# A change to a kernel

A Trainium2 kernel in raw Bass. Each change is traced through the code before it is run; then its result is given, and at the end why.

## The inputs

From the reference program:

~~~python
D_MODEL = 1024
BATCH = 1
SEQ = 512
DEPTH = 1
N_MEM = 256
ROPE_THETA = 500000.0
Q_BLOCK = 128
NEG_INF = -1e30
LN_EPS = 1e-5
RMS_EPS = 1e-6
DIFF_HEADS = 4
DIFF_QK_DIM = 64
DIFF_V_DIM = 128
DIFF_ROT_DIM = DIFF_QK_DIM // 4
MLA_HEADS = 4
MLA_Q_RANK = 256
MLA_KV_RANK = 128
MLA_NOPE_DIM = 128
MLA_ROPE_DIM = 64
MLA_V_DIM = 128
MIX_WIDTH = DIFF_HEADS * DIFF_V_DIM + MLA_HEADS * MLA_V_DIM
DIFF_Q_COLS = DIFF_HEADS * 2 * DIFF_QK_DIM
DIFF_K_COLS = DIFF_HEADS * 2 * DIFF_QK_DIM
DIFF_V_COLS = DIFF_HEADS * DIFF_V_DIM
IN_COLS = DIFF_Q_COLS + DIFF_K_COLS + DIFF_V_COLS + MLA_Q_RANK + MLA_KV_RANK + MLA_ROPE_DIM
IN_SPLITS = (DIFF_Q_COLS,
             DIFF_Q_COLS + DIFF_K_COLS,
             DIFF_Q_COLS + DIFF_K_COLS + DIFF_V_COLS,
             DIFF_Q_COLS + DIFF_K_COLS + DIFF_V_COLS + MLA_Q_RANK,
             DIFF_Q_COLS + DIFF_K_COLS + DIFF_V_COLS + MLA_Q_RANK + MLA_KV_RANK)
MEM_HEADS = 4
MEM_HEAD_DIM = 128
N_EXPERTS = 64
TOP_K = 8
~~~

The reference program's inputs, by name, type and shape:

~~~text
x: float32 [1, 512, 1024]
mem: float32 [1, 256, 1024]
positions: int32 [1, 512]
w_in: float32 [1, 1024, 1984]
lam_q1: float32 [1, 64]
lam_k1: float32 [1, 64]
lam_q2: float32 [1, 64]
lam_k2: float32 [1, 64]
diff_subln_g: float32 [1, 128]
mla_q_norm_g: float32 [1, 256]
mla_w_uq: float32 [1, 256, 768]
mla_kv_norm_g: float32 [1, 128]
mla_w_ukv: float32 [1, 128, 1024]
mla_out_norm_g: float32 [1, 128]
w_o: float32 [1, 1024, 1024]
ln1_g: float32 [1, 1024]
ln1_b: float32 [1, 1024]
mem_w_q: float32 [1, 1024, 512]
mem_w_k: float32 [1, 1024, 512]
mem_w_v: float32 [1, 1024, 512]
mem_w_o: float32 [1, 512, 1024]
ln2_g: float32 [1, 1024]
ln2_b: float32 [1, 1024]
router_w: float32 [1, 1024, 64]
router_bias: float32 [1, 64]
exp_w_gate: float32 [1, 64, 1024, 256]
exp_w_up: float32 [1, 64, 1024, 256]
exp_w_down: float32 [1, 64, 256, 1024]
sh_w_gate: float32 [1, 1024, 256]
sh_w_up: float32 [1, 1024, 256]
sh_w_down: float32 [1, 256, 1024]
ln3_g: float32 [1, 1024]
ln3_b: float32 [1, 1024]
~~~

## The kernel

This version passes the check below. Parts that the changes do not touch are left out, as marked.

~~~python
import math
from contextlib import ExitStack
import concourse.bass as bass
import numpy as np
from concourse import mybir
F32 = mybir.dt.float32
BF16 = mybir.dt.bfloat16
I32 = mybir.dt.int32
U32 = mybir.dt.uint32
ALU = mybir.AluOpType
ACT = mybir.ActivationFunctionType
AX = mybir.AxisListType
P = 128
# ... lines 14 to 17 left out
N_MEM = 256
IN_COLS = 1984
LAT = 1536
# ... lines 21 to 31 left out
TOP_K = 8
# ... lines 33 to 36 left out
RMS_EPS = 1e-6
SCALE_D = QK_D ** -0.5
SCALE_M = (NOPE + ROPE) ** -0.5
SCALE_X = 128 ** -0.5
# ... lines 41 to 43 left out
MEM_AT = tuple(k + at for k in range(6) for at in (0.2, 0.5))
# ... lines 45 to 98 left out
def build(nc, x, mem, positions, w_in, lam_q1, lam_k1, lam_q2, lam_k2, diff_subln_g, mla_q_norm_g,
# ... lines 100 to 105 left out
    with ctx:
# ... lines 107 to 112 left out
        AT = sb("act_transposed", [P, NC, SEQ])
        W = sb("weights", [P, 8192])
        PR = sb("proj", [P, NT, IN_COLS])
# ... lines 116 to 138 left out
        MS = sb("max_sum", [P, 4, 16])
# ... lines 140 to 160 left out
        banks = [ctx.enter_context(nc.psum_tensor(f"bank{i}", [P, 512], F32)) for i in range(8)]
# ... lines 162 to 195 left out
        O = [AT[:, :, (1 + i) * P:(2 + i) * P] for i in range(2)]
# ... lines 197 to 201 left out
        OC = PR[:, :, LAT:LAT + P]
        SQ = PR[:, 3, LAT + 192:LAT + 192 + P]
# ... lines 204 to 265 left out
        dve_step, act_step = sem("dve_step"), sem("act_step")
# ... lines 267 to 272 left out
        scores_done, negmax_ready, exp_done, mixed_p = (
            sem("scores_done"), sem("negmax_ready"), sem("exp_done"), sem("mixed_p"))
        pt_done, pt_copied, o_done, o_copied = sem("pt_done"), sem("pt_copied"), sem("o_done"), sem("o_copied")
        o_normed = sem("o_normed")
        aux_done, aux_act, aux_dve = sem("projection_done"), sem("projection_copied_act"), sem("projection_copied_dve")
# ... lines 278 to 304 left out
        diag_ready, summed = sem("diagonal_ready"), sem("choices_summed")
        added, centred, out_stored = sem("choices_added"), sem("rows_centred"), sem("out_stored")
        merged, mean_ready, squared = sem("rows_merged"), sem("row_mean_ready"), sem("row_squares_summed")
        ln3_pool, scaled = sem("ln3_done_by_pool"), sem("rows_scaled")
        FRONT = ([("xT", t, h) for t in range(2) for h in range(2)]
                 + [("proj", n, 0) for n in range(4)]
                 + [("proj", n, t) for t in range(1, NT) for n in range(4)]
                 + [("kmem", 0)]
                 + [("cqT", 0), ("cqT", 1), ("ckvT",), ("kpT",)]
                 + [("qkT", c) for c in range(8)]
                 + [("qp", t) for t in range(NT)]
                 + [("qn", h) for h in range(HD)] + [("kn", h) for h in range(HD)]
                 + [("vm", t) for t in range(NT)]
                 + [("qpT", 0), ("qpT", 1)])
        AT_GROUP = {g: j for j, g in enumerate(FRONT)}
        def on_dve(j):
            return j % 2 == 1 or FRONT[j][0] in ("qp", "cqT")
        def copied(eng, j):
            same = on_dve(j)
            n = sum(on_dve(i) == same for i in range(j + 1))
            eng.wait_ge(grp_dve if same else grp_act, n)
        timed = sorted([(8.0 * t + k, ("dm"[k % 2], t, k // 2)) for t in range(NT) for k in range(8)]
                       + [(8 * t + XU + k, ("x", t, k)) for t in range(NT) for k in range(4)])
        UNITS = [unit for _, unit in timed]
        UNIT = {unit: u for u, unit in enumerate(UNITS)}
# ... lines 330 to 336 stand in the diff
            EVENTS += [(b + 8.6, "norm_heads", t), (b + OUT0 + 1.1, "ln1_half", t), (b + LN1A, "ln1_stats", t),
                       (b + LN1Z, "ln1_z", t), (OUT2_AT[t][0] + 0.1, "ln2_half", t), (OUT2_AT[t][2], "ln2_stats", t)]
            EVENTS += [(b + HTA + 0.2 + 0.3 * i, "ln1_affine", (t, i)) for i in range(4)]
            if t < NT - 1:
                EVENTS += [(OUT2_AT[t][3], "ln2_z", t)]
                EVENTS += [(OUT2_AT[t][3] + 0.2 + 0.3 * i, "ln2_affine", (t, i)) for i in range(4)]
            else:
                EVENTS += [(OUT2_AT[t][2] + 0.05, "ln2_rows", t), (OUT2_AT[t][3], "ln2_bias", t)]
            for at, job, part in ([(b + 9.5, ("mixT", t, g), None) for g in range(2)]
                                  + [(b + OUT0 + i * 2 + k, ("out", t, i), k) for i in range(2) for k in range(2)]
                                  + [(b + HTA, ("hT", t, g), None) for g in range(2)]
                                  + [(b + QCA + 0.5 * k, ("qc", t), k) for k in range(2)]
                                  + [(b + M2T, ("mix2T", t), None)]
                                  + [(OUT2_AT[t][i], ("out2", t, i), None) for i in range(2)]
                                  + [(H2T_AT[t], ("h2T", t, g), None) for g in range(2)]):
                EVENTS.append((at, "aux", (job, part)))
        EVENTS += [(LOGITS_AT[k], "aux", (("logits", k), None)) for k in range(2)]
# ... lines 354 to 360 stand in the diff
        JOBS = [e[2][0] for e in EVENTS if e[1] == "aux" and last_part(*e[2])]
        JOB = {job: j for j, job in enumerate(JOBS)}
        assert [e[2][0] for e in EVENTS if e[1] == "aux" and e[2][1] in (None, 0)] == JOBS
        def job_on_dve(job):
            return job[0] in ("out", "out2") or (job[0] in ("hT", "h2T") and job[2] == 1)
        def job_copied(eng, job):
            j, same = JOB[job], job_on_dve(job)
            n = sum(job_on_dve(i) == same for i in JOBS[:j + 1])
            eng.wait_ge(aux_dve if same else aux_act, n)
        POW, col = {}, 0
        asks = [("lat", t) for t in range(NT)]
        for _, what, arg in EVENTS:
            if what == "values" and arg[0] == "m" and arg[2] == HD - 1:
                asks.append(("mix", arg[1]))
            elif what in ("ln1_stats", "ln2_stats"):
                asks.append((what[:3], arg))
        asks += [("ln3", t) for t in range(NT)]
        for name in asks:
            width = {"lat": 2, "mix": 8}.get(name[0], 1)
            POW[name] = (len(POW), col, width)
            col += width
        SHIFTS = [name for name in POW if name[0] == "ln1" or name[0] == "ln2" and name[1] < NT - 1]
        def shift(name):
            at = 2 + 4 * (name[0] == "ln2")
            return SHIFTS.index(name), MV[:, at:at + 1]
# ... lines 386 to 388 left out
        STEP0, s = [], 0
        for kind, _, _ in UNITS:
            STEP0.append(s)
            s += 2 if kind == "d" else 1
        UNIT_OF_STEP = [u for u, (k, _, _) in enumerate(UNITS) for _ in range(2 if k == "d" else 1)]
        def steps(u):
            return range(STEP0[u], STEP0[u] + (2 if UNITS[u][0] == "d" else 1))
        def keys(u):
            kind, t, _ = UNITS[u]
            return N_MEM if kind == "x" else (t + 1) * P
        def front_dest(eng, j, copy):
            g = FRONT[j]
            bank = banks[j % 8]
            four = bank[:, :].rearrange("p (c n) -> p c n", c=4)
            if g[0] == "xT":
                copy(AT[:, 4 * g[2]:4 * g[2] + 4, g[1] * P:(g[1] + 1) * P], four, None)
            elif g[0] == "proj":
                c0, w = BLOCKS[g[1]]
                copy(PR[:, g[2], c0:c0 + w], bank[:, 0:w], None)
            elif g[0] == "cqT":
                copy(CQT[:, g[1], :], bank[:, :], gcol[:, g[1]:g[1] + 1])
            elif g[0] == "ckvT":
                copy(CKVT, bank[:, :], gcol[:, 2:3])
            elif g[0] == "kpT":
                copy(KPT, bank[:, :], None)
            elif g[0] == "qkT":
                copy((QDT if g[1] < 4 else KDT)[:, g[1] % 4, :], bank[:, :], None)
            elif g[0] == "kmem":
                copy(KMT[:, 2 * g[1]:2 * g[1] + 2, :], bank[:, :].rearrange("p (h n) -> p h n", h=2), None)
            elif g[0] == "qn":
                copy(QNT[:, g[1], :], bank[:, :], None)
            elif g[0] == "kn":
                copy(KNT[:, g[1], :], bank[:, :], None)
            elif g[0] == "vm":
# ... lines 423 to 428 stand in the diff
            return k * N_LAST + LAST_ITEM0
        def lag(b):
            return 1 if b == 0 else 2
        def ring(b):
            return b % 3
        def last_ring(b):
            return (LAST_ITEM0 + b) % 3
        def ring_uses(k, b):
            return b // 3
        def last_uses(k, b):
            return k * (N_LAST // 3) + (LAST_ITEM0 + b) // 3
        block = ctx.enter_context(nc.Block())
        def gate_weights(eng, b, e):
            if b == BESIDE:
                eng.dma_start(BESIDE_GATE, exp_w_gate[0, e, :, :].rearrange("e (p c) n -> (e p) c n", c=NC)
                              ).then_inc(gate_in[b], 16)
                return
            eng.dma_start(SLOTS[b][0][:, 0, :, :], exp_w_gate[0, e, :, :].rearrange("e (p c) n -> (e p) c n", c=NC)
                          ).then_inc(gate_in[b], 16)
        def up_weights(eng, b, e):
            if b == BESIDE:
                for i, at in enumerate((slice(0, 6), slice(6, NC))):
                    eng.dma_start(BESIDE_UP[i], exp_w_up[0, e, :, :].rearrange("e (p c) n -> (e p) c n", c=NC)[:, at, :]
                                  ).then_inc(up_in[b], 16)
# ... lines 453 to 462 left out
        def _(sp):
# ... lines 464 to 467 left out
            def quarters(dst, src, s):
                for q in range(4):
                    sp.dma_start(dst[32 * q:32 * q + 32, :].rearrange("i (g n) -> i g n", g=4),
# ... lines 471 to 476 left out
            for w, dst in ((mem_w_k, WK), (mem_w_v, WV)):
                sp.dma_start(dst, w[0, :, :].rearrange("(p c) n -> p c n", c=NC)).then_inc(wkv_in, 16)
# ... lines 479 to 489 left out
            sp.wait_ge(aux_done, JOB[("kmem", 1)] + 1)
            sp.dma_start(WO[:, 0:4, :], out_rows[:, 0:4, :]).then_inc(wo_in[0], 16)
            sp.wait_ge(aux_done, JOB[("vmem", 1)] + 1)
# ... lines 493 to 497 left out
            sp.wait_ge(o_done, UNIT[("m", NT - 1, HD - 1)] + 1)
# ... lines 499 to 502 left out
            sp.wait_ge(aux_done, JOB[("out", NT - 1, 1)] + 1)
# ... lines 504 to 507 left out
            sp.wait_ge(aux_done, JOB[("out2", NT - 1, 1)] + 1)
# ... lines 509 to 524 left out
            sp.wait_ge(aux_done, JOB[("logits", 1)] + 1)
# ... lines 526 to 621 left out
        def _(pool):
# ... lines 623 to 658 left out
            def powers(names):
                for name in names:
                    n, cols = power(name)
                    pool.wait_ge(pow_asked, n + 1)
                    pool.tensor_tensor(cols, cols, half[:, 0:cols.shape[1]], ALU.pow).then_inc(pow_done, 1)
# ... lines 664 to 685 left out
            def ln_power(name):
                powers([name])
                if name in SHIFTS:
                    n, cols = power(name)
                    i, nm = shift(name)
                    pool.wait_ge(pow_done, n + 1)
                    pool.tensor_tensor(nm, nm, cols, ALU.mult).then_inc(shift_ready, 1)
# ... lines 693 to 701 left out
            for _, what, arg in EVENTS:
                if what == "values" and arg[0] == "m" and arg[2] == HD - 1:
                    powers([("mix", arg[1])])
                elif what in ("ln1_stats", "ln2_stats"):
                    ln_power((what[:3], arg))
                elif what in ("ln1_affine", "ln2_affine"):
                    t, i = arg
                    if i == 0 and what == "ln1_affine":
                        pool.wait_ge(aux_done, JOB[("hT", t, 1)] + 1)
# ... lines 711 to 715 left out
                    if what == "ln1_affine":
# ... lines 717 to 721 left out
            pool.wait_ge(aux_done, JOB[("out2", NT - 1, 1)] + 1)
# ... lines 723 to 739 left out
            def gather(col, p):
                if isinstance(col, int):
                    at = [lists[:, g, col:col + 1] for g in range(4)]
                else:
# ... lines 744 to 747 left out
                    at = [idx_col[:, p, g:g + 1] for g in range(4)]
                for g in range(4):
                    pool.indirect_dma_start(
                        out=XG[p][:, g * 256:(g + 1) * 256], out_offset=None,
                        in_=h2_rows.rearrange("t (q d) -> (t q) d", q=4),
                        in_offset=bass.IndirectOffsetOnAxis(ap=at[g], axis=0),
                        bounds_check=last_quarter, oob_is_err=False).then_inc(xg_in[p], 16)
            def scatter(s, col, p):
                pool.wait_ge(y_act, s + 2)
                pool.wait_ge(y_dve, s + 2)
                if isinstance(col, int):
                    at = choices[:, col:col + 1]
                else:
# ... lines 761 to 763 left out
                    at = to_col[:, p:p + 1]
                pool.indirect_dma_start(
                    out=y_rows, out_offset=bass.IndirectOffsetOnAxis(ap=at, axis=0),
# ... lines 767 to 778 left out
            def stretch(s, n, at):
                for b in range(n):
                    turned(s + b, isinstance(s, int) and s + b == 0)
                    gather(s + (b + 3), at(b))
                    if b:
                        scatter(s + (b - 1), s + (b - 1), at(b - 1))
                scatter(s + (n - 1), s + (n - 1), at(n - 1))
# ... lines 786 to 812 left out
        def _(act):
# ... lines 814 to 827 left out
            def copy(dst, src, s, scale=1.0):
                act.activation(dst, src, ACT.Copy, scale=scale).then_inc(s, 1)
            def drain_group(j):
                act.wait_ge(grp_done, j + 1)
                front_dest(act, j, lambda dst, src, g: copy(dst, src, grp_act, 1.0 if g is None else g))
            def lam():
                act.wait_ge(lam_dots, 1)
                act.activation(lam_sc[:, 2:4], lam_sc[:, 0:2], ACT.Exp).then_inc(lam_exps, 1)
            for j in range(len(FRONT)):
                if not on_dve(j):
                    drain_group(j)
                if FRONT[j] == ("xT", 1, 0):
                    small_loads()
                if FRONT[j] == ("proj", 2, 1):
                    act.wait_ge(range_ready, 1)
                    act.activation(sinT[:, :, :], sinT[:, :, :], ACT.Sin).then_inc(trig_ready, 1)
                    act.activation(cosT[:, :, :], cosT[:, :, :], ACT.Sin).then_inc(trig_ready, 1)
                    lam()
            def exps(u):
                kind = UNITS[u][0]
                n = keys(u)
                scale = {"d": SCALE_D, "m": SCALE_M, "x": SCALE_X}[kind]
                for s in steps(u):
                    act.wait_ge(negmax_ready, s + 1)
                    if s >= 4:
                        act.wait_ge(pt_done, UNIT_OF_STEP[s - 4] + 1)
                    act.activation(PB[s % 4][:, 0:n], banks[s % 4][:, 0:n], ACT.Exp,
                                   bias=MS[:, 1, s % 16:s % 16 + 1], scale=scale,
                                   accum_out=MS[:, 2, s % 16:s % 16 + 1]).then_inc(exp_done, 1)
            def pt_copy(u):
                act.wait_ge(pt_done, u + 1)
                if u >= 2:
                    act.wait_ge(o_done, u - 1)
                copy(PTB[u % 2][:, 0:keys(u)], banks[4][:, 0:keys(u)], pt_copied)
            def copy_job(job):
                j = JOB[job]
                act.wait_ge(aux_done, j + 1)
                v = banks[6 + j % 2][:, :].rearrange("p (c n) -> p c n", c=4)
                if job[0] == "mixT":
                    g = job[2]
                    copy(MIXT[:, 4 * g:4 * g + 4, :], v, aux_act, gcol[:, 5 - g:6 - g])
                elif job[0] == "hT":
                    act.wait_ge(ln1_col_in, 32)
                    for c in range(4):
                        last = act.activation(H1T[:, c, :], v[:, c, :], ACT.Identity, bias=ln1_col[:, 1, c:c + 1],
                                              scale=ln1_col[:, 0, c:c + 1])
                    last.then_inc(aux_act, 1)
                elif job[0] == "qc":
                    copy(QCT, v, aux_act)
                elif job[0] == "mix2T":
                    copy(OCT, v, aux_act)
                elif job[0] == "kmem":
                    copy(KMT[:, 2 * job[1]:2 * job[1] + 2, :], banks[6 + j % 2][:, :].rearrange("p (h n) -> p h n", h=2),
                         aux_act)
                elif job[0] == "vmem":
                    copy(VM[:, job[1], :], banks[6 + j % 2][:, :], aux_act)
                elif job[0] == "logits":
                    t0, n = (0, NT - 1) if job[1] == 0 else (NT - 1, 1)
                    act.activation(SC[:, t0:t0 + n, :], banks[6 + j % 2][:, 0:n * N_EXP]
                                   .rearrange("p (t e) -> p t e", t=n), ACT.Sigmoid).then_inc(aux_act, 1)
                else:
                    copy(AT[:, 0:4, job[1] * P:(job[1] + 1) * P], v, aux_act)
            def normalise(name, t, done):
                n, cols = power((name, t))
                i, nm = shift((name, t))
                act.wait_ge(shift_ready, i + 1)
                act.activation(X[:, t, :], X[:, t, :], ACT.Identity, bias=nm, scale=cols).then_inc(done, 1)
            act.wait_ge(gains_ready, 1)
            for _, what, arg in EVENTS:
                if what == "ln1_z":
# ... lines 898 to 904 stand in the diff
                elif what == "aux" and last_part(*arg) and not job_on_dve(arg[0]):
                    copy_job(arg[0])
            def silu(q, b, ago=2):
                act.wait_ge(gu_done, q + 1)
                if not isinstance(q, int) or q >= 2:
                    act.wait_ge(h_ready, q + (1 - ago))
                act.activation(SG[b % 2], banks[b % 2][:, 0:F_EXP], ACT.Silu).then_inc(silu_done, 1)
            def ht_copy(q, b, ago=2):
                act.wait_ge(ht_done, q + 1)
                if not isinstance(q, int) or q >= 2:
                    act.wait_ge(down_done, q + (1 - ago))
                copy(HT[b % 2], banks[7][:, 0:256].rearrange("p (c n) -> p c n", c=2), ht_copied)
            def y_copy(s, b, p, uses):
                act.wait_ge(down_done, s + (b + NT + 1))
                if not isinstance(uses, int) or uses:
                    act.wait_ge(y_free[p], uses * 16)
                copy(Y[p][:, 0:512], y_banks(b)[0][:, :], y_act)
            for q in range(NT):
                silu(q, q)
                ht_copy(q, q)
            act.wait_ge(first_turned, 1)
            for i, bank in enumerate((banks[6], banks[0])):
                copy(XGT[0][:, 4 * i:4 * i + 4, :], bank[:, :].rearrange("p (c n) -> p c n", c=4), xt_first)
            def final_rows():
                act.wait_ge(counts_ready, 1)
                for i, g in enumerate((ln3_g, ln3_b)):
                    act.dma_start(LN3[:, i, :], g[0:1, :].partition_broadcast(P)).then_inc(ln3_in, 16)
                for j, (t, k) in enumerate(PE_TERMS):
                    act.activation(DIAG[:, j, :], ident[:, :], ACT.Copy,
                                   scale=gk[:, t * TOP_K + k:t * TOP_K + k + 1]).then_inc(diag_ready, 1)
            def stretch(s, k, n, at, uses):
                for b in range(n):
# ... lines 937 to 941 left out
                    if b:
                        y_copy(s, b - 1, at(b - 1), uses(k, b - 1))
                y_copy(s, n - 1, at(n - 1), uses(k, n - 1))
# ... lines 945 to 955 left out
            for t in range(NT):
                act.wait_ge(mean_ready, t + 1)
                act.activation(SQZ, X[:, t, :], ACT.Square, bias=LNS[:, t, 2:3], accum_out=LNS[:, t, 3:4]
                               ).then_inc(squared, 1)
                if t in POOL_TILES:
                    n, cols = power(("ln3", t))
                    act.wait_ge(centred, t + 1)
                    act.wait_ge(pow_done, n + 1)
                    for i in range(2):
                        h = slice(i * 512, (i + 1) * 512)
                        act.activation(ZC[t][:, h], ZC[t][:, h], ACT.Copy, scale=cols).then_inc(scaled, 1)
        @block.vector
        def _(dve):
            step = Chain(dve, dve_step)
            def drain_group(j):
                dve.wait_ge(grp_done, j + 1)
                def copy(dst, src, gain):
                    if gain is None:
                        dve.tensor_copy(dst, src).then_inc(grp_dve, 1)
                    else:
                        dve.tensor_scalar(dst, src, gain, None, ALU.mult).then_inc(grp_dve, 1)
                front_dest(dve, j, copy)
# ... lines 978 to 1001 left out
            def lam_products():
                for i in range(2):
                    step(dve.tensor_tensor_reduce(out=TMP[:, 256:256 + QK_D], in0=lam_in[:, 2 * i, :],
                                                  in1=lam_in[:, 2 * i + 1, :], scale=1.0, scalar=0.0,
                                                  op0=ALU.mult, op1=ALU.add, accum_out=lam_sc[:, i:i + 1]))
# ... lines 1007 to 1012 left out
            def rsqrt(name):
                n, cols = power(name)
                dve.wait_ge(pow_done, n + 1)
                return cols
            def latent_sums(t):
                copied(dve, AT_GROUP[("proj", 0, t)])
                n, cols = power(("lat", t))
                for i, (c0, w) in enumerate(((LAT, 256), (LAT + 256, 128))):
                    v = PR[:, t, c0:c0 + w]
                    step(dve.tensor_tensor_reduce(out=TMP[:, 0:w], in0=v, in1=v, scale=1.0 / w, scalar=RMS_EPS,
                                                  op0=ALU.mult, op1=ALU.add, accum_out=cols[:, i:i + 1]))
                dve.nop().then_inc(pow_asked, 1)
            def latent_scale(t):
                cols = rsqrt(("lat", t))
                for i, (c0, w) in enumerate(((LAT, 256), (LAT + 256, 128))):
                    v = PR[:, t, c0:c0 + w]
                    dve.tensor_scalar(v, v, cols[:, i:i + 1], None, ALU.mult).then_inc(lat_normed, 1)
# ... lines 1030 to 1067 left out
            def turn(dst, src, s):
                dve.transpose(dst.rearrange("p c (g i) -> p g c i", g=4),
# ... lines 1070 to 1100 left out
                    latent_scale(3)
                    key_rotation()
                    head_rotation(3)
            def maxima(u):
                kind = UNITS[u][0]
                scale = {"d": SCALE_D, "m": SCALE_M, "x": SCALE_X}[kind]
                for s in steps(u):
                    c = slice(s % 16, s % 16 + 1)
                    dve.wait_ge(scores_done, s + 1)
                    step(dve.reduce_max(MS[:, 0, c], banks[s % 4][:, 0:keys(u)], AX.X))
                    dve.tensor_scalar(MS[:, 1, c], MS[:, 0, c], -scale, None, ALU.mult).then_inc(negmax_ready, 1)
            def probabilities(u):
                s0 = STEP0[u]
                c0 = slice(s0 % 16, s0 % 16 + 1)
                if UNITS[u][0] != "d":
                    dve.wait_ge(exp_done, s0 + 1)
                    dve.reciprocal(MS[:, 3, c0], MS[:, 2, c0]).then_inc(mixed_p, 1)
                    return
                c1 = slice((s0 + 1) % 16, (s0 + 1) % 16 + 1)
                n = keys(u)
                dve.wait_ge(exp_done, s0 + 2)
                dve.reciprocal(MS[:, 3, c0], MS[:, 2, c0]).then_inc(dve_step, 1)
                step.n += 1
                step(dve.reciprocal(MS[:, 3, c1], MS[:, 2, c1]))
                step(dve.tensor_scalar(PB[(s0 + 1) % 4][:, 0:n], PB[(s0 + 1) % 4][:, 0:n], MS[:, 3, c1],
                                       lam_sc[:, 5:6], ALU.mult, ALU.mult))
                dve.scalar_tensor_tensor(PB[s0 % 4][:, 0:n], PB[s0 % 4][:, 0:n], MS[:, 3, c0],
# ... lines 1128 to 1134 stand in the diff
                if kind == "x":
                    dve.wait_ge(mixed_p, u + 1)
                    if t and h == 0:
                        dve.wait_ge(aux_done, JOB[("mix2T", t - 1)] + 1)
                    dve.tensor_scalar(OC[:, h, :], o, r, None, ALU.mult).then_inc(o_copied, 1)
                    return
                g = h + (4 if kind == "m" else 0)
                dst = O[t % 2][:, g, :]
                if t >= 2 and g == 0:
                    dve.wait_ge(aux_done, JOB[("mixT", t - 2, 1)] + 1)
                if kind == "d":
                    step(dve.tensor_copy(dst, o))
                else:
                    dve.wait_ge(mixed_p, u + 1)
                    step(dve.tensor_scalar(dst, o, r, None, ALU.mult))
                n, cols = power(("mix", t))
                dve.tensor_tensor_reduce(out=SQ, in0=dst, in1=dst, scale=1.0 / P, scalar=RMS_EPS,
                                         op0=ALU.mult, op1=ALU.add, accum_out=cols[:, g:g + 1]).then_inc(o_copied, 1)
                dve.wait_ge(o_copied, u + 1)
                if g == 7:
                    dve.nop().then_inc(pow_asked, 1)
            def norm_heads(t):
                cols = rsqrt(("mix", t))
                v = O[t % 2]
                dve.tensor_tensor(v, v, cols.unsqueeze(2).to_broadcast([P, 8, P]), ALU.mult).then_inc(o_normed, 1)
            def norm_half(name, t, i):
                k = 2 * (name == "ln2") + i
                step(dve.bn_stats(ST[:, k, :], X[:, t, i * 512:(i + 1) * 512]))
            def norm_stats(name, t):
                norm_half(name, t, 1)
                if t:
                    dve.wait_ge(ln1_z if name == "ln1" else ln2_z, t)
                mv = MV[:, 4 * (name == "ln2"):]
                k = 2 * (name == "ln2")
                step(dve.bn_aggr(mv[:, 0:2], ST[:, k:k + 2, :]))
                step(dve.tensor_scalar(mv[:, 2:3], mv[:, 0:1], -1.0, None, ALU.mult))
                n, cols = power((name, t))
                dve.tensor_scalar(cols, mv[:, 1:2], LN_EPS, None, ALU.add).then_inc(pow_asked, 1)
            def norm_rows(name, t, rows, loaded):
                v = X[:, t, :]
                mv = MV[:, 4 * (name == "ln2"):]
                dve.wait_ge(loaded, 32)
                step(dve.scalar_tensor_tensor(v, v, mv[:, 0:1], rows[:, 0, :], ALU.subtract, ALU.mult))
            def norm_bias(name, t, rows, done):
                v = X[:, t, :]
                cols = rsqrt((name, t))
                dve.scalar_tensor_tensor(v, v, cols, rows[:, 1, :], ALU.mult, ALU.add).then_inc(done, 1)
                dve.wait_ge(done, 1)
            def copy_job(job):
                j = JOB[job]
                dve.wait_ge(aux_done, j + 1)
                bank = banks[6 + j % 2]
                t, i = job[1], job[-1]
                if job[0] in ("out", "out2"):
                    if job[0] == "out" and t >= 2:
                        dve.wait_ge(x_again, 32)
                    if job[0] == "out2":
                        dve.wait_ge(ln1_done, 2 * (t + 1))
                    v = X[:, t, i * 512:(i + 1) * 512]
                    step.tell(dve.scalar_tensor_tensor(v, v, ALPHA, bank[:, :], ALU.mult, ALU.add),
                              aux_dve, sum(map(job_on_dve, JOBS[:j + 1])))
                else:
                    four = bank[:, :].rearrange("p (c n) -> p c n", c=4)
                    if job[0] == "hT":
                        dve.wait_ge(ln1_col_in, 32)
                        for c in range(4):
                            last = dve.tensor_scalar(H1T[:, 4 + c, :], four[:, c, :], ln1_col[:, 0, 4 + c:5 + c],
                                                     ln1_col[:, 1, 4 + c:5 + c], ALU.mult, ALU.add)
                    else:
                        last = dve.tensor_copy(AT[:, 4:8, t * P:(t + 1) * P], four)
                    last.then_inc(aux_dve, 1)
            for _, what, arg in EVENTS:
                if what == "scores":
                    maxima(UNIT[arg])
                elif what == "probabilities":
                    probabilities(UNIT[arg])
                elif what == "values":
                    values(UNIT[arg])
                elif what == "norm_heads":
                    norm_heads(arg)
                elif what in ("ln1_stats", "ln2_stats"):
                    norm_stats(what[:3], arg)
                elif what in ("ln1_half", "ln2_half"):
                    norm_half(what[:3], arg, 0)
                elif what == "ln2_rows":
                    norm_rows("ln2", arg, LN2, ln2_in)
                elif what == "ln2_bias":
                    norm_bias("ln2", arg, LN2, ln2_last)
                elif what == "aux" and last_part(*arg) and job_on_dve(arg[0]):
                    copy_job(arg[0])
            def hidden(q, b, ago=2):
                dve.wait_ge(silu_done, q + 1)
                if not isinstance(q, int) or q >= 2:
                    dve.wait_ge(ht_done, q + (1 - ago))
                dve.tensor_tensor(HS[b % 2], SG[b % 2], banks[b % 2][:, F_EXP:2 * F_EXP], ALU.mult).then_inc(h_ready, 1)
            def small(i, w=NT * N_GRP):
                return R8[:, i, 0:w]
            def grouped(v):
                return v.rearrange("p t (g e) -> p (t g) e", g=N_GRP)
            def per_group(v):
                return v.unsqueeze(2).to_broadcast([P, NT * N_GRP, N_GRP])
            job_copied(dve, ("logits", 0))
            job_copied(dve, ("logits", 1))
            big = 1e30
            step(dve.tensor_tensor(CH[:, :, :], SC[:, :, :], rbias[:, :].unsqueeze(1).to_broadcast([P, NT, N_EXP]),
# ... lines 1240 to 1289 left out
            step(dve.scalar_tensor_tensor(equal, n_row, n_col, equal, ALU.is_gt, ALU.add, accum_out=rank_col))
            step(dve.tensor_scalar(perm, e_row[0:N_EXP, 0:N_EXP], rank_col, None, ALU.is_equal))
            step(dve.tensor_copy(permb[:, 2, :], perm))
            for i, (tab, colm) in enumerate(((base_tab, base_col), (cap_tab, cap_col))):
                step(dve.tensor_tensor_reduce(out=equal, in0=perm, in1=tab[0:N_EXP, :], scale=1.0, scalar=0.0,
                                              op0=ALU.mult, op1=ALU.add, accum_out=colm))
# ... lines 1296 to 1390 left out
            def gate_of_choices(t):
                for k in range(TOP_K):
                    j = t * TOP_K + k
                    step(dve.scalar_tensor_tensor(T2[:, t, :], POSM[:, t, :], posk[:, j:j + 1], GATE[:, t, :],
                                                  ALU.is_equal, ALU.mult, accum_out=gk[:, j:j + 1]))
# ... lines 1396 to 1433 left out
            def rows_loaded(k, b, at, uses):
                return uses(k, b) + (0 if at(b) == 0 else 1)
            def stretch(s, k, n, at, uses):
                for b in range(n):
                    xg_transpose(s + (b + 1), at(b + 1), rows_loaded(k, b + 1, at, uses))
                    hidden(s + (b + NT), b, lag(b))
                    if b:
                        y_copy(s, b - 1, at(b - 1), uses(k, b - 1))
# ... lines 1442 to 1447 left out
                y_copy(s, n - 1, at(n - 1), uses(k, n - 1))
# ... lines 1449 to 1464 left out
            for t in range(NT):
# ... lines 1466 to 1468 left out
                for i, h in enumerate(half_row):
                    dve.wait_ge(summed, 2 * t + i + 1)
                    dve.scalar_tensor_tensor(X[:, t, h], PAIRS[0][t][:, 0, h], gk[:, t * TOP_K:t * TOP_K + 1],
                                             banks[2 * t + i][:, :], ALU.mult, ALU.add, accum_out=LNS[:, t, i:i + 1]
# ... lines 1473 to 1477 left out
                n, cols = power(("ln3", t))
                dve.wait_ge(squared, t + 1)
                dve.tensor_scalar(cols, LNS[:, t, 3:4], 1.0 / D, LN_EPS, ALU.mult, ALU.add).then_inc(pow_asked, 1)
                if t not in POOL_TILES:
                    dve.wait_ge(centred, t + 1)
                    cols = rsqrt(("ln3", t))
                    for h in half_row:
                        dve.scalar_tensor_tensor(X[:, t, h], ZC[t][:, h], cols, LN3[:, 1, h], ALU.mult, ALU.add
# ... lines 1486 to 1488 left out
        def _(pe):
            pe.wait_ge(const_ready, 1)
            def product(out_ap, pairs):
                for c, (a, b) in enumerate(pairs):
                    last = nc.tensor.matmul(out_ap, a, b, start=(c == 0), stop=(c == len(pairs) - 1))
                return last
# ... lines 1495 to 1518 left out
            for j, g in list(enumerate(FRONT))[8:]:
# ... lines 1520 to 1522 left out
                if kind == "proj":
# ... lines 1524 to 1530 left out
                    last = product(bank[:, 0:w], [(AT[:, c, t * P:(t + 1) * P], WIN[:, c, c0:c0 + w]) for c in range(NC)])
# ... lines 1532 to 1541 left out
                elif kind == "kmem":
                    pe.wait_ge(wkv_in, 32)
                    pe.wait_ge(mem_turned, 2)
                    for i in range(2):
                        h = 2 * g[1] + i
                        last = product(bank[:, i * N_MEM:(i + 1) * N_MEM],
                                       [(WK[:, c, h * P:(h + 1) * P], MEMT[:, c, :]) for c in range(NC)])
                elif kind == "qn":
# ... lines 1550 to 1553 left out
                    last = product(bank[:, :], [(WUQ[:, c, c0:c0 + NOPE], CQT[:, c, :]) for c in range(2)])
                elif kind == "kn":
                    copied(pe, AT_GROUP[("ckvT",)])
                    c0 = g[1] * 2 * P
                    last = product(bank[:, :], [(WUKV[:, c0:c0 + P], CKVT)])
                elif kind == "vm":
                    v = WUKV.rearrange("p (h k n) -> p h k n", h=HD, k=2)[:, :, 1, :]
                    last = product(bank[:, :], [(CKVT[:, g[1] * P:(g[1] + 1) * P], v)])
                elif kind == "qp":
# ... lines 1563 to 1566 left out
                    last = product(bank[:, 0:HD * ROPE], [(CQT[:, c, g[1] * P:(g[1] + 1) * P], v[:, c, :, NOPE:NOPE + ROPE])
# ... lines 1568 to 1577 left out
            def scores(u):
                kind, t, h = UNITS[u]
# ... lines 1580 to 1583 left out
                if kind == "d":
                    s0 = STEP0[u]
                    if s0 >= 4:
                        pe.wait_ge(exp_done, s0 - 3)
                    if s0 >= 3:
                        pe.wait_ge(exp_done, s0 - 2)
                    for k in range(2):
                        r = slice(k * QK_D, (k + 1) * QK_D)
                        nc.tensor.matmul(banks[(s0 + k) % 4][:, 0:n], QDT[r, h, q], KDT[r, h, 0:n], start=True, stop=False,
                                         skip_group_check=True)
                    for k in range(2):
                        nc.tensor.matmul(banks[(s0 + k) % 4][:, n - P:n], identb[:, :], maskb[:, :], start=False, stop=True,
                                         skip_group_check=True).then_inc(scores_done, 1)
                    return
                s = STEP0[u]
                if s >= 4:
                    pe.wait_ge(exp_done, s - 3)
                bank = banks[s % 4]
                if kind == "m":
                    r = slice((h % 2) * ROPE, (h % 2 + 1) * ROPE)
                    pairs = [(QNT[:, h, q], KNT[:, h, 0:n]), (QPT[r, h // 2, q], KPT[r, 0:n])]
                else:
                    pairs = [(QCT[:, h, :], KMT[:, h, :])]
                for c, (a, b) in enumerate(pairs):
                    last = nc.tensor.matmul(bank[:, 0:n], a, b, start=(c == 0),
                                            stop=(kind == "x"), skip_group_check=True)
                if kind != "x":
                    last = nc.tensor.matmul(bank[:, n - P:n], identb[:, :], maskb[:, :], start=False, stop=True,
                                            skip_group_check=True)
                last.then_inc(scores_done, 1)
            def p_transposes(u):
                if UNITS[u][0] == "d":
                    pe.wait_ge(mixed_p, u + 1)
                else:
                    pe.wait_ge(exp_done, STEP0[u] + 1)
                if u >= 1:
                    pe.wait_ge(pt_copied, u)
                p = PB[STEP0[u] % 4]
                transposes(banks[4], [p[:, c * P:(c + 1) * P] for c in range(keys(u) // P)]).then_inc(pt_done, 1)
# ... lines 1623 to 1630 stand in the diff
                elif kind == "m":
# ... lines 1632 to 1638 stand in the diff
                j = JOB[job]
                bank = banks[6 + j % 2]
                if j >= 2 and part in (None, 0):
                    job_copied(pe, JOBS[j - 2])
                if kind == "mixT":
                    pe.wait_ge(o_normed, t + 1)
                    last = transposes(bank, [O[t % 2][:, 4 * job[2] + c, :] for c in range(4)])
                elif kind == "kmem":
                    h = 2 * job[1] + part // 2
                    cols = slice((part // 2) * N_MEM, (part // 2 + 1) * N_MEM)
                    for c in range(4 * (part % 2), 4 * (part % 2) + 4):
                        last = nc.tensor.matmul(bank[:, cols], WK[:, c, h * P:(h + 1) * P], MEMT[:, c, :],
                                                start=(c == 0), stop=(c == NC - 1))
                elif kind == "vmem":
                    for c in range(2 * part, 2 * part + 2):
                        last = nc.tensor.matmul(bank[:, :], MEMT[:, c, job[1] * P:(job[1] + 1) * P], WV[:, c, :],
                                                start=(c == 0), stop=(c == NC - 1))
                elif kind == "out":
                    if part == 0:
                        for g in range(2):
                            job_copied(pe, ("mixT", t, g))
                    pe.wait_ge(wo_in[part], 16)
                    n0 = job[2] * 512
                    for c in range(4 * part, 4 * part + 4):
# ... lines 1663 to 1673 left out
                elif kind == "qc":
# ... lines 1675 to 1678 left out
                    for h in (2 * part, 2 * part + 1):
                        last = product(bank[:, h * P:(h + 1) * P],
                                       [(WQ[:, c, h * P:(h + 1) * P], H1T[:, c, :]) for c in range(NC)])
                elif kind == "mix2T":
                    pe.wait_ge(o_copied, UNIT[("x", t, HD - 1)] + 1)
                    last = transposes(bank, [OC[:, c, :] for c in range(4)])
                elif kind == "out2":
                    job_copied(pe, ("mix2T", t))
                    pe.wait_ge(wo2_in, 16)
                    n0 = job[2] * 512
                    last = product(bank[:, :], [(OCT[:, c, :], WO2[:, c, n0:n0 + 512]) for c in range(4)])
                elif kind == "logits":
                    pe.wait_ge(rw_in, 16)
                    t0, n = (0, NT - 1) if job[1] == 0 else (NT - 1, 1)
                    for t in range(t0, t0 + n):
                        for g in range(2):
                            job_copied(pe, ("h2T", t, g))
                        last = product(bank[:, (t - t0) * N_EXP:(t - t0 + 1) * N_EXP],
                                       [(AT[:, c, t * P:(t + 1) * P], RW[:, c, :]) for c in range(NC)])
                if last_part(job, part):
                    last.then_inc(aux_done, 1)
            for _, what, arg in EVENTS:
                if what == "scores":
                    scores(UNIT[arg])
                elif what == "transpose":
                    p_transposes(UNIT[arg])
                elif what == "values":
                    values(UNIT[arg])
                elif what == "aux":
                    aux_job(*arg)
            pe.wait_ge(exp_done, STEP0[-1] + 1)
            for j in JOBS[-2:]:
                job_copied(pe, j)
            pe.wait_ge(pt_copied, len(UNITS))
# ... lines 1713 to 1718 left out
            def down_half(i, b, w):
                return product(y_banks(b)[i][:, :], [(HT[b % 2][:, c, :], w[:, c, i * 512:(i + 1) * 512])
# ... lines 1721 to 1735 left out
            def rank_products():
                pe.wait_ge(sel_ready, 1)
                for t in range(NT):
                    pairs = [(beforeb[:, :], selb[:, t, :])] + [(onesb[:, :], selb[:, k, :]) for k in range(t)]
                    product(banks[5][:, t * N_EXP:(t + 1) * N_EXP], pairs)
                product(banks[5][:, NT * N_EXP:(NT + 1) * N_EXP], [(onesb[:, :], selb[:, k, :]) for k in range(NT)])
                product(banks[5][0:N_EXP, 320:321], [(selb[:, k, :], onesb[:, 0:1]) for k in range(NT)]
# ... lines 1743 to 1749 left out
            def list_products():
                pe.wait_ge(onehots_ready, 1)
                product(banks[6][:, 0:2 * LIST_COLS],
# ... lines 1753 to 1789 left out
            def stretch(s, items, turn, at, overlap=True):
# ... lines 1791 to 1802 left out
                for b in range(n):
# ... lines 1804 to 1808 left out
                    for g, (arrived, done) in enumerate(((gate_in, gate_done), (up_in, gu_done))):
# ... lines 1810 to 1813 left out
                        for c in range(NC):
                            for r, w in parts[b]:
                                last = nc.tensor.matmul(banks[b % 2][r, g * F_EXP:(g + 1) * F_EXP], XGT[at(b)][:, c, r],
# ... lines 1817 to 1891 left out
~~~

## The check

Each version is built for the chip and then run in the instruction-level simulator with its race detector on. The run must end, and the outputs must be finite and agree with the reference within bounds. A version can fail by a data race, a semaphore race, a deadlock, NaN or inf, wrong values, a read of memory that it has not written, or a refusal by the build. The simulator fills memory that was never written with NaN and refuses most reads of bytes that still belong to an earlier tile. The race detector takes semaphore waits and drains, with what follows from them, as order. Queue order serves between TensorE's matmuls and transposes, except in the row-tile case below; on another engine it does not order a compute instruction's write after an earlier compute instruction's read, whatever the distance. It also counts as data races, when nothing orders them, two engines on one PSUM bank and 32-partition quadrant, reads included; two matmuls from different row tiles of one tiling mode into one bank and quadrant; and two Pool instructions in which different Q7 cores both read or both write the same 16 partitions, the cores being counted from each operand's start partition. A wait on an engine's compute instruction covers its earlier compute instructions. Most reads of SBUF or PSUM bytes last written under another tensor's name are refused, padding included.

## Change 1, to the kernel above

~~~diff
--- before.py
+++ after.py
@@ -330,7 +330,8 @@
         EVENTS = []
         for u, (at, unit) in enumerate(timed):
             two_ahead = max(at - 2, timed[u - 2][0]) if u >= 2 else at - 2
-            EVENTS += [(two_ahead, "scores", unit), (at - 0.1, "probabilities", unit),
+            exps_at = max(two_ahead, timed[u - 2][0] + 0.45) if u >= 2 else two_ahead
+            EVENTS += [(two_ahead, "scores", unit), (exps_at, "exps", unit), (at - 0.1, "probabilities", unit),
                        (at + 0.4, "transpose", unit), (at + 1.1, "values", unit)]
         for t in range(NT):
             b = 8 * t
@@ -354,7 +355,7 @@
         mem_parts = [(job, part) for job in (("kmem", 1), ("vmem", 0), ("vmem", 1)) for part in range(PARTS[job[0]])]
         EVENTS += [(MEM_AT[i], "aux", arg) for i, arg in enumerate(mem_parts)]
         EVENTS.sort(key=lambda e: e[0])
-        for what in ("scores", "transpose", "values"):
+        for what in ("scores", "exps", "transpose", "values"):
             assert UNITS == [e[2] for e in EVENTS if e[1] == what]
         def last_part(job, part):
             return part is None or part == PARTS[job[0]] - 1
@@ -423,6 +424,8 @@
                 copy(VML[:, g[1], :], bank[:, :], None)
             elif g[0] == "qpT":
                 copy(QPT[:, g[1], :], bank[:, :], None)
+        def value_half(u):
+            return banks[5][:, (u % 2) * P:(u % 2 + 1) * P]
         def y_banks(b):
             return banks[2 + 2 * (b % 2):4 + 2 * (b % 2)]
         def last_start(k):
@@ -898,7 +901,7 @@
                     normalise("ln1", arg, ln1_z)
                 elif what == "ln2_z":
                     normalise("ln2", arg, ln2_z)
-                if what == "scores":
+                if what == "exps":
                     exps(UNIT[arg])
                 elif what == "transpose":
                     pt_copy(UNIT[arg])
@@ -1128,7 +1131,7 @@
                                          PB[(s0 + 1) % 4][:, 0:n], ALU.mult, ALU.add).then_inc(mixed_p, 1)
             def values(u):
                 kind, t, h = UNITS[u]
-                o = banks[5][:, 0:P]
+                o = value_half(u)
                 s0 = STEP0[u]
                 r = MS[:, 3, s0 % 16:s0 % 16 + 1]
                 dve.wait_ge(o_done, u + 1)
@@ -1623,8 +1626,8 @@
             def values(u):
                 kind, t, h = UNITS[u]
                 pe.wait_ge(pt_copied, u + 1)
-                if u >= 1:
-                    pe.wait_ge(o_copied, u)
+                if u >= 2:
+                    pe.wait_ge(o_copied, u - 1)
                 pt = PTB[u % 2]
                 if kind == "d":
                     v = [PR[:, c, 1024 + h * P:1024 + (h + 1) * P] for c in range(t + 1)]
@@ -1632,7 +1635,7 @@
                     v = [VML[:, c, h * P:(h + 1) * P] for c in range(t + 1)]
                 else:
                     v = [VM[:, c, h * P:(h + 1) * P] for c in range(2)]
-                product(banks[5][:, 0:P],
+                product(value_half(u),
                         [(pt[:, c * P:(c + 1) * P], b) for c, b in enumerate(v)]).then_inc(o_done, 1)
             def aux_job(job, part):
                 kind, t = job[:2]
~~~

### Trace

1. The diff, hunk by hunk.
- EVENTS: a new event `"exps"` per unit at `exps_at`, for the ACT queue.
- Assert: `"exps"` joins the kinds that must keep UNITS order.
- `value_half(u)`: columns 0:128 or 128:256 of PSUM `banks[5]`, by the parity of u.
- ACT loop: `exps` runs on the new event instead of on `"scores"`.
- DVE `values`: `o = value_half(u)`.
- PE `values`: the wait on `o_copied` goes from `u` (for u >= 1) to `u - 1` (for u >= 2).
- PE product: its output is `value_half(u)`.

2. Event times and the assert. With `timed` starting d at 0, m at 1, d at 2, m at 3 (no x unit assumed among them, since XU is left out), `exps_at` is -2 for u = 0, -1 for u = 1, max(0, 0.45) = 0.45 for u = 2, and 1.45 for u = 3. Both terms of the max are nondecreasing in u, because `timed` is sorted. The sort by time is stable, so equal times keep UNITS order. The assert holds.

3. Can the later `exps` close a cycle? On ACT, exps(2) at 0.45 now stands behind pt_copy(0) at 0.4. pt_copy(0) waits `pt_done >= 1`, and PE's p_transposes(0) at 0.4 waits `mixed_p >= 1`, which DVE gives at -0.1 after exps(0) at -2. Before p_transposes(0), PE issues scores(2) at 0. That is a d unit with s0 = 3, so only `s0 >= 3` holds: `exp_done >= 1`, met by exps(0). No ring there.

4. The same for a middle pair. For unit u+2 of kind d, PE waits `exp_done >= s0 - 2`, which covers steps up to s0 - 3, the first step of unit u when u+1 is m. exps(u) stands at at(u-2) + 0.45, behind pt_copy(u-2); the transposes of u-2 stand on PE at at(u-2) + 0.4, before scores(u+2) at at(u). For u+2 of kind m, the wait covers steps up to s - 4, an earlier unit still. Inside `exps`, `pt_done` is asked for `UNIT_OF_STEP[s - 4]`: step 4 (u = 2) asks for unit 0, whose transposes are already ahead. Around x units the times depend on XU, which is left out; units of one kind of stream are 1 apart, so at(u) - at(u-2) is at least 1, and exps(u) still precedes pt_copy(u) at at(u) + 0.4. No deadlock appears in the printed lines.

5. Do the exps overwrite PB too early, or does PE overwrite a score bank being read? PE's writes to `banks[s % 4]` are still gated by `exp_done`, and `exps` itself still waits `negmax_ready` and `pt_done`. The increments keep step order, so the meaning of each count is unchanged.

6. Shapes and legality of `value_half`. Its output is 128 fp32 columns, 512 bytes at byte 0 or 512 of a 2 KiB bank, within one bank. DVE reads one PSUM input. `MS` and `dst` are unaffected. `product` writes every column that DVE then reads, under the same tensor name.

7. Do the has_written bits suffer? values(1) begins with `start=True` on columns 128:256, and the clear covers the whole bank on the quadrants. Unit 0's group is finished by then on PE, and the Trainium skill's PSUM page says that only bits, not data, are cleared. Half 0 keeps its numbers, and no group is open across units. The values stay right.

8. Overwriting the same half: PE values(2) writes half 0 and waits `o_copied >= 1`, which DVE raises in values(0) through the `tensor_tensor_reduce(...).then_inc(o_copied, 1)`. That instruction follows the read of `o`, passed through `step`, and a wait on an engine's compute instruction covers its earlier compute instructions. For x units the reading `tensor_scalar` increments itself. Reuse of a half is closed.

9. The opposite halves: may PE write half 1 while DVE reads half 0? Both lie in bank 5, and all 128 partitions, hence all four quadrants, are used by both. The Trainium skill's PSUM page says a collision goes by bank and 32-partition quadrant, and that disjoint columns of one bank still raise it. So an order between DVE values(u-1) and PE values(u) is still required. The old `pe.wait_ge(o_copied, u)` gave it; the new line gives only unit u-2.

10. Run it at u = 1. PE values(1) executes `pe.wait_ge(pt_copied, 2)` and, since `u >= 2` is false, no wait on `o_copied`. DVE values(0) executes `dve.wait_ge(o_done, 1)` and then `step(dve.tensor_copy(dst, o))` from bank 5, columns 0:128. The order from PE values(0) to that read exists. Is there one from the read to PE values(1)?

11. Indirect routes for u = 1.
- `pt_copied >= 2` comes from ACT pt_copy(1), which waits `pt_done >= 2`; its `o_done` wait is skipped for u < 2.
- p_transposes(1) is kind m, so it waits `exp_done >= 3`, which rests on maxima(1) on DVE, queued at -1, ahead of values(0) at 1.1. It also waits `pt_copied >= 1`, which is unit 0's copy on ACT.
- PE scores(3) at 1 and scores(4) at 2 precede values(1) at 2.1. scores(4) has s0 = 6 and asks at most `exp_done >= 4`, whose maxima(2) stands on DVE at 0, before values(0).
- The kmem and vmem jobs up to then are copied by ACT, since `job_on_dve` names only out, out2, hT and h2T.
No route passes through DVE after its bank 5 read.

12. A middle trip, u = 2, kind d: p_transposes(2) waits `mixed_p >= 3`, raised by probabilities(2) on DVE at 1.9. DVE values(1) stands at 2.1, after it, so that semaphore does not cover the read of half 1. PE values(2) asks `o_copied >= 1`, only unit 0. The same gap recurs. The last unit also asks only for the unit two before; some trips may be ordered by aux jobs, but the first is not.

13. Weighing: the event change, the bit clearing and the half reuse close. The relaxed `o_copied` wait leaves PE's matmul into one half of bank 5 unordered with DVE's read of the other half, beginning at unit 1, on every schedule by the order relation. Numbers would otherwise be right in the simulator. The forecast is a data race, reported as a PSUM bank conflict between TensorE and VectorE on `banks[5]`.

Verdict before the run: it fails with a data race (chance of passing: 4 in 100).

### Result

The version failed with a data race.

~~~text
PsumBankConflict: PSUM bank conflict (core 0): PE WRITE(bank5) and the earlier DVE READ(bank5) both use PSUM bank 5, partitions 0-31, and nothing orders them: the earlier instruction is DVE instruction #182 and engine PE is only synchronized with DVE instructions through #178.
Prior Instruction I-3413 : DVE TensorCopy wait:S[o_done]>=1 out=[dt.float32@act_transposed_set+128:[[4096, 128], [1, 128]]] in=[dt.float32@bank5_set:[[512, 128], [1, 128]]]  update:S[dve_step]++1
Current Instruction I-5515 :  PE Matmult wait:S[pt_copied]>=2 out=[dt.float32@bank5_set+128:[[512, 128], [1, 128]]] in=[dt.float32@expert_slots_set+9728:[[24576, 128], [1, 128]], dt.float32@proj_set+4480:[[7936, 128], [1, 128]]] start_tensor_calc=True stop_tensor_calc=True tile_size=(128, 128) tile_position=(0, 0)  update:S[o_done]++1
~~~

## Why change 1 failed

Another version passed the same check. Against the failing version (the hunks that bear on the fault; 2 others are left out):

~~~diff
--- before.py
+++ after.py
@@ -424,8 +424,6 @@
                 copy(VML[:, g[1], :], bank[:, :], None)
             elif g[0] == "qpT":
                 copy(QPT[:, g[1], :], bank[:, :], None)
-        def value_half(u):
-            return banks[5][:, (u % 2) * P:(u % 2 + 1) * P]
         def y_banks(b):
             return banks[2 + 2 * (b % 2):4 + 2 * (b % 2)]
         def last_start(k):
@@ -862,6 +860,24 @@
                 if u >= 2:
                     act.wait_ge(o_done, u - 1)
                 copy(PTB[u % 2][:, 0:keys(u)], banks[4][:, 0:keys(u)], pt_copied)
+            def o_copy(u):
+                kind, t, h = UNITS[u]
+                o = banks[5][:, 0:P]
+                act.wait_ge(o_done, u + 1)
+                if kind == "x":
+                    dst = OC[:, h, :]
+                    if t and h == 0:
+                        act.wait_ge(aux_done, JOB[("mix2T", t - 1)] + 1)
+                else:
+                    g = h + (4 if kind == "m" else 0)
+                    dst = O[t % 2][:, g, :]
+                    if t >= 2 and g == 0:
+                        act.wait_ge(aux_done, JOB[("mixT", t - 2, 1)] + 1)
+                if kind == "d":
+                    copy(dst, o, o_copied)
+                else:
+                    act.wait_ge(mixed_p, u + 1)
+                    copy(dst, o, o_copied, MS[:, 3, STEP0[u] % 16:STEP0[u] % 16 + 1])
             def copy_job(job):
                 j = JOB[job]
                 act.wait_ge(aux_done, j + 1)
@@ -1129,31 +1147,14 @@
                                        lam_sc[:, 5:6], ALU.mult, ALU.mult))
                 dve.scalar_tensor_tensor(PB[s0 % 4][:, 0:n], PB[s0 % 4][:, 0:n], MS[:, 3, c0],
                                          PB[(s0 + 1) % 4][:, 0:n], ALU.mult, ALU.add).then_inc(mixed_p, 1)
-            def values(u):
+            def head_squares(u):
                 kind, t, h = UNITS[u]
-                o = value_half(u)
-                s0 = STEP0[u]
-                r = MS[:, 3, s0 % 16:s0 % 16 + 1]
-                dve.wait_ge(o_done, u + 1)
-                if kind == "x":
-                    dve.wait_ge(mixed_p, u + 1)
-                    if t and h == 0:
-                        dve.wait_ge(aux_done, JOB[("mix2T", t - 1)] + 1)
-                    dve.tensor_scalar(OC[:, h, :], o, r, None, ALU.mult).then_inc(o_copied, 1)
-                    return
                 g = h + (4 if kind == "m" else 0)
-                dst = O[t % 2][:, g, :]
-                if t >= 2 and g == 0:
-                    dve.wait_ge(aux_done, JOB[("mixT", t - 2, 1)] + 1)
-                if kind == "d":
-                    step(dve.tensor_copy(dst, o))
-                else:
-                    dve.wait_ge(mixed_p, u + 1)
-                    step(dve.tensor_scalar(dst, o, r, None, ALU.mult))
+                v = O[t % 2][:, g, :]
                 n, cols = power(("mix", t))
-                dve.tensor_tensor_reduce(out=SQ, in0=dst, in1=dst, scale=1.0 / P, scalar=RMS_EPS,
-                                         op0=ALU.mult, op1=ALU.add, accum_out=cols[:, g:g + 1]).then_inc(o_copied, 1)
                 dve.wait_ge(o_copied, u + 1)
+                step(dve.tensor_tensor_reduce(out=SQ, in0=v, in1=v, scale=1.0 / P, scalar=RMS_EPS,
+                                              op0=ALU.mult, op1=ALU.add, accum_out=cols[:, g:g + 1]))
                 if g == 7:
                     dve.nop().then_inc(pow_asked, 1)
             def norm_heads(t):
@@ -1626,8 +1627,8 @@
             def values(u):
                 kind, t, h = UNITS[u]
                 pe.wait_ge(pt_copied, u + 1)
-                if u >= 2:
-                    pe.wait_ge(o_copied, u - 1)
+                if u >= 1:
+                    pe.wait_ge(o_copied, u)
                 pt = PTB[u % 2]
                 if kind == "d":
                     v = [PR[:, c, 1024 + h * P:1024 + (h + 1) * P] for c in range(t + 1)]
@@ -1635,7 +1636,7 @@
                     v = [VML[:, c, h * P:(h + 1) * P] for c in range(t + 1)]
                 else:
                     v = [VM[:, c, h * P:(h + 1) * P] for c in range(2)]
-                product(value_half(u),
+                product(banks[5][:, 0:P],
                         [(pt[:, c * P:(c + 1) * P], b) for c, b in enumerate(v)]).then_inc(o_done, 1)
             def aux_job(job, part):
                 kind, t = job[:2]
~~~

The rule comes from the check's text and the PSUM page: two engines conflict by PSUM bank and 32-partition quadrant, so disjoint columns do not separate them. `value_half(u)` puts unit 0 in columns 0:128 and unit 1 in columns 128:256 of the same `banks[5]`, on all 128 partitions.

DVE `values(0)` reads half 0 after `o_done>=1` (I-3413, instruction #182). PE `values(1)` writes at `bank5_set+128` (I-5515) after `pt_copied>=2` only, because `if u >= 2:` skips the `o_copied` wait at u = 1. What `pt_copied` brings from DVE lies before that read, and the message says PE is synchronized only through #178. In the original kernel `pe.wait_ge(o_copied, u)` protected this pair.

The repair restores `if u >= 1:` with `pe.wait_ge(o_copied, u)` and drops `value_half`. The reader becomes `o_copy` on ACT, whose copy itself raises `o_copied`, and the DVE read of the bank goes. This cures the fault, since every write into bank 5 by `values` now follows the previous unit's read.

A chip would be harmed whenever the two overlap in time: the PSUM page measures `PSUM_COLLISION`, status 1004 and wrong read data for a TensorE write against a VectorE read, disjoint columns included. The chip case is not run.

The trace in hindsight. The forecast was right. Step 9 decided it by asking for an order by bank and quadrant; steps 10 and 11 showed that none exists at u = 1, where the wait is `pt_copied` 2 and no `o_copied`.

Recounted: unit 2 starts at step 3, unit 4 at step 6 with `exp_done` at most 4, and unit 1 waits `exp_done` 3; all agree.

Step 2 assumed no x unit among the first trips, and step 4 reasoned around the left-out `XU`; neither carries the verdict. The result settles that no left-out line orders the first pair. Step 12's claim that the gap recurs at u = 2 is likely but not named by the message. No second fault was named.

To carry over. When a change splits one PSUM bank into column halves to let TensorE run ahead of the engine that drains it, check that every matmul is still ordered after the other engine's read of either half, because the conflict goes by bank and quadrant.
